# A change to a kernel

A Trainium2 kernel in Tile. Each change is traced through the code before it is run; then its result is given, and at the end why.

## The inputs

From the reference program:

~~~python
D_MODEL = 1024
BATCH = 1
SEQ = 2048
DEPTH = 1
CHUNK = 64
N_META = 16
D_CONV = D_MODEL // 2
N_SB_HEADS = 8
SB_HEAD_DIM = 64
D_SB = N_SB_HEADS * SB_HEAD_DIM
D_MIX = D_CONV + D_SB
CONV_WIDTH = 31
Q_BLOCK = 128
D_IN_PROJ = 3 * D_CONV + 4 * D_SB
RMS_EPS = 1e-6
LN_EPS = 1e-5
kernel_name = "hymba_conformer_stickbreaking_trunk"
_drawn_inputs = setup_inputs
def setup_inputs(seed: int = 0) -> dict:
    key = jax.random.key(seed)
    ks = jax.random.split(key, 12)
    f32 = jnp.float32
    nrm = lambda k, shape, s: jax.random.normal(k, shape, f32) * s
    return {
        "x": nrm(ks[0], (BATCH, SEQ, D_MODEL), 1.0),
        "meta_tokens": nrm(ks[1], (N_META, D_MODEL), 1.0),
        "pre_norm_g": 1.0 + nrm(ks[2], (DEPTH, D_MODEL), 0.02),
        "post_norm_g": 1.0 + nrm(ks[3], (DEPTH, D_MODEL), 0.02),
        "w_in": nrm(ks[4], (DEPTH, D_MODEL, D_IN_PROJ), D_MODEL ** -0.5),
        "conv_w": nrm(ks[5], (DEPTH, CONV_WIDTH, D_CONV), CONV_WIDTH ** -0.5),
        "conv_b": nrm(ks[6], (DEPTH, D_CONV), 0.02),
        "conv_ln_g": 1.0 + nrm(ks[7], (DEPTH, D_CONV), 0.02),
        "conv_ln_b": nrm(ks[8], (DEPTH, D_CONV), 0.02),
        "w_pw2": nrm(ks[9], (DEPTH, D_CONV, D_CONV), D_CONV ** -0.5),
        "b_pw2": nrm(ks[10], (DEPTH, D_CONV), 0.02),
        "w_out": nrm(ks[11], (DEPTH, D_MIX, D_MODEL), D_MIX ** -0.5),
    }
def setup_inputs(seed=0):
    import zlib
    import numpy as np
    out = dict(_drawn_inputs(seed))
    spreads = {}
    factors = {'post_norm_g': 4.248,
     'conv_b': 3.023,
     'conv_ln_g': 4.783,
     'conv_ln_b': 5.923,
     'b_pw2': 3.341}
    for name, (base, spread) in spreads.items():
        noise = np.random.default_rng([zlib.crc32(name.encode()), seed]).standard_normal(out[name].shape)
        drawn = base * np.exp(spread * noise) if base else spread * noise
        out[name] = __import__('jax').numpy.asarray(drawn.astype(out[name].dtype))
    for name, factor in factors.items():
        out[name] = (out[name] * factor).astype(out[name].dtype)
    return out
~~~

## The kernel

This version passes the check below. Parts that the changes do not touch are left out, as marked.

~~~python
from contextlib import ExitStack, nullcontext
import numpy as np
import concourse.bass as bass
import concourse.tile as tile
from concourse import mybir
from concourse._compat import with_exitstack
from concourse.masks import make_identity
F32 = mybir.dt.float32
F32R = mybir.dt.float32r
BF16 = mybir.dt.bfloat16
AF = mybir.ActivationFunctionType
ALU = mybir.AluOpType
PSUM = bass.MemoryType.PSUM
DRAM = bass.MemoryType.DRAM
P = 128
D = 1024
KD = D // P
SEQ = 2048
NM = 16
TC = 512
NCH = SEQ // TC
NTB = TC // P
CC = 512
NJ = CC // P
NH = 8
HD = 64
CW = 31
HIST = CW - 1
NPROJ = 3584
OC = 256
MS = NM + 1
SCALE = HD ** -0.5
EV, WR, WH, BE, PR = 6, 2, 4, 8, 5
AHEAD, BEHIND = 1.0, 0.5
URGENT = 0
EARLY = 6
FL = 24
LAG = 3
SHARE = (1.0, 1.0, 1.0, 1.0)
PRE = 2
BANKS = {"mm": 2, "T": 5, "av": 1}
G_A, G_B, G_CG, G_Q, G_K, G_V, G_SG = (4 * i for i in range(7))
@with_exitstack
def trunk(ctx: ExitStack, tc: tile.TileContext, x, meta, cpack, post_g, w_in, w_pw2, w_out, out):
    nc = tc.nc
    const = ctx.enter_context(tc.tile_pool(name="const", bufs=1))
    sb = ctx.enter_context(tc.tile_pool(name="sb", bufs=1))
    ps = ctx.enter_context(tc.tile_pool(name="ps", bufs=1, space=PSUM))
    dr = ctx.enter_context(tc.tile_pool(name="dr", bufs=1, space=DRAM))
    def T(tag, shape, bufs, dt=F32):
        return sb.tile(shape, dt, tag=tag, name=tag, bufs=bufs)
    def PT(tag, shape):
        bufs = BANKS[tag]
        return ps.tile(shape, F32, tag=tag, name=tag, bufs=bufs)
    ident = const.tile([P, P], F32, name="ident")
    make_identity(nc, ident)
    cp = const.tile([P, NJ * CW + KD + 4 * NJ], F32, name="cp")
    cw = cp[:, 0 : NJ * CW].rearrange("p (j w) -> p j w", w=CW)
    o = NJ * CW
    preg = cp[:, o : o + KD]
    o += KD
    convb = cp[:, o : o + NJ]
    lng = cp[:, o + NJ : o + 2 * NJ]
    lnb = cp[:, o + 2 * NJ : o + 3 * NJ]
    bpw = cp[:, o + 3 * NJ : o + 4 * NJ]
    nhalf = const.tile([P, 1], F32, name="nhalf")
    nc.gpsimd.memset(nhalf, -0.5)
    tri = const.tile([P, P], F32, name="tri")
    nc.gpsimd.memset(tri, 0.0)
    zero = nc.gpsimd.to_reg(0.0)
    one = nc.gpsimd.to_reg(1.0)
# ... lines 72 to 74 left out
    zcol = const.tile([P, 1], F32, name="zcol")
    nc.gpsimd.memset(zcol, 0.0)
    vm = const.tile([P, 2, NJ, P], F32R, name="vm")
    km = const.tile([P, 2, NJ, 2 * NM], F32R, name="km")
    zt = const.tile([P, TC], F32, name="zt")
    cm = const.tile([P, NTB, NH, MS], F32, name="cm")
    sgm = const.tile([P, NTB, NH, MS], F32, name="sgm")
    ct = [const.tile([P, HIST + TC], F32, name=f"ct{j}") for j in range(NJ)]
    def clear():
        for j in range(NJ):
            nc.gpsimd.memset(ct[j][:, 0 : HIST - NM], 0.0)
        nc.gpsimd.memset(km.bitcast(F32), 0.0)
        nc.gpsimd.memset(vm.bitcast(F32), 0.0)
        nc.gpsimd.memset(cm, 0.0)
        nc.gpsimd.memset(sgm, 0.0)
    kscr = dr.tile([NH, 2, HD, NM + SEQ], F32, name="kscr")
    qscr = dr.tile([NH, 2, HD, NM + SEQ], F32, name="qscr")
    vscr = dr.tile([NJ, NM + SEQ, 2 * P], F32, name="vscr")
    sscr = dr.tile([NCH, NJ, P, TC], F32, name="sscr")
    gscr = dr.tile([NCH, NJ, P, TC], F32, name="gscr")
    u_now = []
    xs = {}
    mark = {}
    def behind(what):
        return tc.issue_after(mark[what].ins) if what in mark else nullcontext()
    def rstd_of(acc, n, eps, rows=P, cols=1):
        v = T("st1", [P, cols], 4)
        nc.gpsimd.tensor_scalar(v[:rows], acc[:rows], 1.0 / n, eps, op0=ALU.mult, op1=ALU.add)
        r = T("st2", [P, cols], 4)
        nc.gpsimd.tensor_tensor(
            r[:rows], v[:rows], nhalf[:rows].to_broadcast([rows, cols]), op=ALU.pow
        )
        return r
    def ev():
        return T("ev", [P, NM + TC], EV)
    def sumsq(t, rows=P):
        junk = T("ev", [P, D], EV, BF16)
        acc = T("st0", [P, 1], 4)
        nc.scalar.activation(junk[:rows], t, AF.Square, accum_out=acc[:rows])
        return acc
    def split(y, hi, lo, eng=nc.gpsimd):
        nc.scalar.activation(hi, y, AF.Copy)
        eng.tensor_tensor(lo, y, hi.bitcast(F32), op=ALU.subtract)
    def specs():
        def proj_specs():
            for j in range(NJ):
                yield w_in, (G_B + j) * P, 0, KD
                yield w_in, (G_A + j) * P, 0, KD
            for g in (G_K, G_V, G_Q):
                for j in range(NJ):
                    yield w_in, (g + j) * P, 0, KD
        def out_specs(k0, k1):
            for n in range(0, D, OC):
                yield w_out, n, k0, k1
        yield from proj_specs()
        for c in range(NCH):
            if c > 0:
                yield from out_specs(0, KD)
            for j in range(NJ):
                yield w_in, (G_SG + j) * P, 0, KD
            for j in range(NJ):
                yield w_in, (G_CG + j) * P, 0, KD
            for j in range(NJ):
                yield w_pw2, j * P, 0, NJ
            if c + 1 < NCH:
                yield from proj_specs()
        yield from out_specs(0, KD - 1)
    def slabs():
        for w, n0, ka, kb in specs():
            step, cols = (2, OC) if w is w_out else (4, P)
            parts = []
            for k0 in range(ka, kb, step):
                k1 = min(k0 + step, kb)
                raw, hi, lo = (
                    T(n, [P, step, cols], bufs, dt)[:, : k1 - k0]
                    for n, bufs, dt in (("wr", WR, F32), ("wh", WH, F32R), ("wl", WH, F32R))
                )
                nc.sync.dma_start(
                    raw, w[k0 * P : k1 * P, n0 : n0 + cols].rearrange("(k p) n -> p k n", p=P)
                )
                late = w is not w_in or n0 // P in range(G_CG, G_CG + NJ)
                split(raw, hi, lo, nc.vector if late else nc.gpsimd)
                parts.append((hi, lo))
            yield (w, n0), parts
    slab_iter = slabs()
    ready = []
    def weights(w, n0):
        key, parts = ready.pop()
        assert key[0] is w and key[1] == n0
        nxt = next(slab_iter, None)
        if nxt is not None:
            ready.append(nxt)
        return parts
    def mm3(pt, w, mh, ml, nk):
        for k in range(nk):
            h, l = (t[:, k % 4, :] for t in w[k // 4])
            nc.tensor.matmul(pt, h, mh(k), start=(k == 0), stop=False)
            nc.tensor.matmul(pt, h, ml(k), start=False, stop=False)
            nc.tensor.matmul(pt, l, mh(k), start=False, stop=(k == nk - 1))
            if k % 2 and k < nk - 1:
                yield 1.32
    def segs(c, with_meta):
        if c == 0 and with_meta:
            h = (NM + TC) // 2
            return [(0, h), (h, h)]
        return [(NM, TC)]
    def new_u():
        u_now[:] = [T(n, [P, KD, NM + TC], 1, F32R) for n in ("uh", "ul")]
    def meta_in():
        uh, ul = u_now
        m = T("q2", [P, D], 2)[:NM]
        nc.sync.dma_start(m, meta)
        nc.sync.dma_start(cp, cpack)
        load_in(0)
        r = rstd_of(sumsq(m, NM), D, 1e-6, NM)
        nc.vector.tensor_scalar(m, m, r[:NM], None, op0=ALU.mult)
        pt = PT("T", [P, KD, NM])
        for k in range(KD):
            nc.tensor.transpose(pt[:, k, :], m[:, k * P : (k + 1) * P], ident[:NM, :NM])
        t = ev()[:, : KD * NM].rearrange("p (k n) -> p k n", n=NM)
        nc.vector.tensor_tensor(
            t, pt, preg.unsqueeze(2).to_broadcast([P, KD, NM]), op=ALU.mult
        )
        hi = uh[:, :, 0:NM]
        nc.scalar.activation(hi, t, AF.Copy)
        nc.vector.tensor_tensor(ul[:, :, 0:NM], t, hi.bitcast(F32), op=ALU.subtract)
    def load_in(c):
        t = T("tok", [P, NTB, D], 1)
        for tb in range(NTB):
            nc.sync.dma_start(t[:, tb], x[c * TC + tb * P : c * TC + (tb + 1) * P, :])
        xs[c] = t
    def norm_in(c):
        rs = []
        with behind("act"):
            for tb in range(NTB):
                rs.append(rstd_of(sumsq(xs[c][:, tb]), D, 1e-6))
        with behind("dve"):
            for tb in range(NTB):
                t = xs[c][:, tb]
                nc.vector.tensor_scalar(t, t, rs[tb], None, op0=ALU.mult)
    def turn_in(c):
        t = xs[c]
        if c:
            new_u()
        uh, ul = u_now
        for k in range(KD):
            pt = PT("T", [P, TC])
            for tb in range(NTB):
                nc.tensor.transpose(
                    pt[:, tb * P : (tb + 1) * P], t[:, tb, k * P : (k + 1) * P], ident
                )
            g = preg[:, k : k + 1]
            nc.scalar.activation(uh[:, k, NM:], pt, AF.Copy, scale=g)
            nc.vector.scalar_tensor_tensor(
                ul[:, k, NM:], pt, g, uh[:, k, NM:].bitcast(F32), op0=ALU.mult, op1=ALU.subtract
            )
            yield 0.43
    def proj(c, g, evac, with_meta):
        w = weights(w_in, g * P)
        uh, ul = u_now
        for o, n in segs(c, with_meta):
            pt = PT("mm", [P, TC])
            for i, t in enumerate(mm3(
                pt[:, :n], w,
                lambda k: uh[:, k, o : o + n], lambda k: ul[:, k, o : o + n], KD,
            )):
                if i == 1 and later:
                    later.pop(0)()
                    t += 0.5
                yield t
            evac(pt[:, :n], o, n)
            yield 1.32
    def qk_proj(c, g, scr, with_meta):
        for j in range(NJ):
            o0 = 0 if (with_meta and c == 0) else NM
            hi = T("ehl", [P, NM + TC], 3, F32R)
            lo = T("ehl", [P, NM + TC], 3, F32R)
            def ev_qk(pt, o, n):
                nc.scalar.activation(hi[:, o : o + n], pt, AF.Copy)
                nc.vector.tensor_tensor(
                    lo[:, o : o + n], pt, hi[:, o : o + n].bitcast(F32), op=ALU.subtract
                )
            yield from proj(c, g + j, ev_qk, with_meta)
            for i, t in ((0, hi), (1, lo)):
                nc.sync.dma_start(
                    scr[2 * j : 2 * j + 2, i, :, c * TC + o0 : (c + 1) * TC + NM],
                    t[:, o0:].bitcast(F32),
                )
            if g == G_Q:
                later.append(lambda hi=hi, lo=lo, j=j: meta_scores(j, hi, lo))
    def meta_scores(j, hi, lo):
        pt = PT("mm", [P, TC])
        zp = pt[: 2 * NM]
        nc.tensor.matmul(zp, km[:, 0, j, :], hi[:, NM:], start=True, stop=False)
        nc.tensor.matmul(zp, km[:, 0, j, :], lo[:, NM:], start=False, stop=False)
        nc.tensor.matmul(zp, km[:, 1, j, :], hi[:, NM:], start=False, stop=True)
        nc.scalar.activation(zt[2 * j * NM : 2 * (j + 1) * NM], zp, AF.Copy)
    def in_proj(c):
        base = HIST - NM
        for j in range(NJ):
            sgb = ev()
            if c > 0:
                nc.vector.tensor_copy(ct[j][:, 0:HIST], ct[j][:, TC : TC + HIST])
            def ev_b(pt, o, n):
                nc.scalar.activation(sgb[:, o : o + n], pt, AF.Sigmoid)
            def ev_a(pt, o, n):
                nc.vector.tensor_tensor(
                    ct[j][:, base + o : base + o + n], pt, sgb[:, o : o + n], op=ALU.mult
                )
            yield from proj(c, G_B + j, ev_b, True)
            yield from proj(c, G_A + j, ev_a, True)
        yield from qk_proj(c, G_K, kscr, True)
        for j in range(NJ):
            vt = ev()
            def ev_v(pt, o, n):
                nc.scalar.activation(vt[:, o : o + n], pt, AF.Copy)
            yield from proj(c, G_V + j, ev_v, True)
            def split_v(vt_rows, rows, t0, nb, j=j):
                pt = PT("T", [P, NTB, 2, HD])
                for b in range(nb):
                    nc.tensor.transpose(
                        pt[:rows, b].rearrange("p h d -> p (h d)"),
                        vt_rows[:, b * rows : (b + 1) * rows], ident,
                    )
                for b in range(0, nb, 2):
                    n = min(2, nb - b)
                    vv = T("ehl", [P, 2, 4, HD], 3, F32R)
                    hi, lo = vv[:rows, 0:n, 0::3, :], vv[:rows, 0:n, 1:3, :]
                    src = pt[:rows, b : b + n]
                    nc.scalar.activation(hi, src, AF.Copy)
                    nc.vector.tensor_tensor(lo, src, hi.bitcast(F32), op=ALU.subtract)
                    t1 = t0 + b * rows
                    nc.sync.dma_start(
                        vscr[j, t1 : t1 + n * rows, :].rearrange("(b p) d -> p b d", p=rows),
                        vv[:rows, 0:n].rearrange("p b k d -> p b (k d)").bitcast(F32),
                    )
            if c == 0:
                split_v(vt[:, 0:NM], NM, 0, 1)
            later.append(lambda vt=vt, f=split_v: f(vt[:, NM:], P, NM + c * TC, NTB))
        if c == 0:
            while later:
                later.pop(0)()
            for h in range(NH):
                e, j = h % 2, h // 2
                rows = slice(e * HD, (e + 1) * HD)
                for i in range(2):
                    nc.sync.dma_start(
                        km[rows, i, j, e * NM : (e + 1) * NM].bitcast(F32), kscr[h, i, :, 0:NM]
                    )
                    blk = (0 if i == 0 else 1) if e == 0 else (3 if i == 0 else 2)
                    nc.sync.dma_start(
                        vm[h * NM : (h + 1) * NM, i, j, rows].bitcast(F32),
                        vscr[j, 0:NM, blk * HD : (blk + 1) * HD],
                    )
        yield from qk_proj(c, G_Q, qscr, False)
    def sb_gate(c):
        for j in range(NJ):
            def ev_g(pt, o, n):
                sg = ev()[:, :TC]
                nc.scalar.activation(sg, pt, AF.Sigmoid)
                nc.vector.tensor_tensor(sg, pt, sg, op=ALU.mult)
                nc.sync.dma_start(gscr[c, j], sg)
            yield from proj(c, G_SG + j, ev_g, False)
    later = []
    todo = []
    parts = []
    keep = {}
    def conv(c):
        accs = []
        for j in range(NJ):
            acc = T("acc", [P, TC], 4)
            nc.vector.tensor_scalar(
                acc, ct[j][:, 0:TC], cw[:, j, 0:1], convb[:, j : j + 1], op0=ALU.mult, op1=ALU.add
            )
            for w in range(1, CW):
                nc.vector.scalar_tensor_tensor(
                    acc, ct[j][:, w : w + TC], cw[:, j, w : w + 1], acc, op0=ALU.mult, op1=ALU.add
                )
            accs.append(acc)
        return accs
    def conv_norm(c, accs, sw):
        xh = []
        for tb in range(NTB):
            pt = PT("T", [P, CC])
            for j in range(NJ):
                nc.tensor.transpose(
                    pt[:, j * P : (j + 1) * P], accs[j][:, tb * P : (tb + 1) * P], ident
                )
            st = T("bst", [P, 6], 2)
            nc.vector.bn_stats(st, pt)
            mv = T("bmv", [P, 2], 2)
            nc.vector.bn_aggr(mv, st)
            r = rstd_of(mv[:, 1:2], 1, 1e-5)
            xt = T("mixc", [P, CC], 8)
            nc.vector.tensor_scalar(xt, pt, mv[:, 0:1], None, op0=ALU.subtract)
            nc.vector.tensor_scalar(xt, xt, r, None, op0=ALU.mult)
            xh.append(xt)
# ... lines 372 to 393 left out
    def conv_gate(c, gates):
        for j in range(NJ):
            gate = T("mixc", [P, TC], 8)
            def ev_g(pt, o, n):
                nc.scalar.activation(gate, pt, AF.Sigmoid)
                nc.vector.tensor_tensor(gate, pt, gate, op=ALU.mult)
            yield from proj(c, G_CG + j, ev_g, False)
            gates.append(gate)
# ... lines 402 to 415 left out
    def braid(one, two, n, first=0):
        for i, w in enumerate(two):
            yield w
            if i < first:
                continue
            for _ in range(n):
                w = next(one, None)
                if w is not None:
                    yield w
        yield from one
    def attention(c, mixs):
        heads = {}
        def load_q(h):
            q2 = T("q2", [P, 2, TC], 2, F32R)
            for i in range(2):
                for half in range(2):
                    nc.sync.dma_start(
                        q2[half * HD : (half + 1) * HD, i, :].bitcast(F32),
                        qscr[h, i, :, NM + c * TC : NM + (c + 1) * TC],
                    )
            heads[h] = dict(q2=q2, prev=[None] * NTB)
        def load_k(h, kc):
            s0 = NM + kc * TC
            kk = T("kk", [P, TC], 2, F32R)
            nc.sync.dma_start(
                kk.bitcast(F32), kscr[h, :, :, s0 : s0 + TC].rearrange("l d s -> (l d) s")
            )
            return kk
        def load_v(h, kc):
            s0, e = NM + kc * TC, h % 2
            vk = T("vk", [P, NTB, P], 2, F32R)
            nc.sync.dma_start(
                vk.bitcast(F32),
                vscr[h // 2, s0 : s0 + TC, e * P : (e + 1) * P].rearrange(
                    "(b p) d -> p b d", p=P
                ),
            )
            return vk
# ... lines 454 to 527 left out
        def finish(h):
            m = (h % 2) * HD
            l = HD - m
            av = heads[h]["av"]
            last = c == NCH - 1 and h >= EARLY
            tmp = keep["s"] if last else ev()[:, :TC]
            nc.scalar.activation(tmp[m : m + HD], av[l : l + HD], AF.Copy)
            nc.vector.tensor_tensor(tmp[m : m + HD], av[m : m + HD], tmp[m : m + HD], op=ALU.add)
            if not last:
                nc.sync.dma_start(sscr[c, h // 2, m : m + HD], tmp[m : m + HD])
            del heads[h]
        order = [(h, kc) for h in range(NH) for kc in range(c, -1, -1)]
        load_q(0)
        kk = load_k(*order[0])
# ... lines 542 to 593 left out
    def meta_keys(c, h0, h1, mixs):
        hs = slice(h0, h1)
        part = h1 - h0 < NH
# ... lines 597 to 609 left out
        yield 0.2, True
        pt = PT("T", [P, TC])
        for r in range(NTB):
            nc.tensor.transpose(
                pt[:, r * P : (r + 1) * P], bm[:, r].rearrange("p h s -> p (h s)"), ident
            )
        if part:
            ah = T("ehl", [P, TC], 3, F32R)
            al = T("ehl", [P, TC], 3, F32R)
        else:
            ah = T("ah", [P, TC], 3, F32R)
            al = T("al", [P, TC], 3, F32R)
        nc.scalar.activation(ah, pt, AF.Copy)
        nc.vector.tensor_tensor(al, pt, ah.bitcast(F32), op=ALU.subtract)
        yield 0.43, True
        for j in range(h0 // 2, h1 // 2):
            if h0:
                gt, sr = keep["gate"], keep["s"]
            else:
                gt = ev()[:, :TC]
                nc.sync.dma_start(gt, gscr[c, j])
                sr = ev()[:, :TC]
                nc.sync.dma_start(sr, sscr[c, j])
            pj = PT("T", [P, TC])
            nc.tensor.matmul(pj, vm[:, 0, j, :], ah, start=True, stop=False)
            nc.tensor.matmul(pj, vm[:, 0, j, :], al, start=False, stop=False)
            nc.tensor.matmul(pj, vm[:, 1, j, :], ah, start=False, stop=True)
            nc.vector.tensor_tensor(sr, pj, sr, op=ALU.add)
            nc.vector.tensor_tensor(sr, sr, gt, op=ALU.mult)
            hi = T("mixs", [P, TC], 8, F32R)
            lo = T("mixs", [P, TC], 8, F32R)
            split(sr, hi, lo, nc.vector if h0 else nc.gpsimd)
            mixs.append((hi, lo))
            yield 0.66, True
    def out_products(w, mix, ks, half):
        bank = PT("mm", [P, 2, OC])
        for i, k in enumerate(ks):
            wh, wl = (t[:, i % 2, :] for t in w[i // 2])
            for b in range(2):
                tb = 2 * half + b
                mh, ml = (t[:, tb * P : (tb + 1) * P] for t in mix[k])
                o = bank[:, b, :]
                nc.tensor.matmul(o, mh, wh, start=(i == 0 and b == 0), stop=False)
                nc.tensor.matmul(o, mh, wl, start=False, stop=False)
                nc.tensor.matmul(o, ml, wh, start=False, stop=(i == len(ks) - 1 and b == 1))
            if i % 2:
                yield 1.36
        yield bank
    def out_part(y, mix, mixs):
        while len(mixs) < NJ - 1:
            yield None
        mix = mix + mixs
        for qn in range(D // OC):
            w = weights(w_out, qn * OC)
            for i in range(2):
                for b in out_products(w, mix, range(KD - 1), i):
                    if isinstance(b, float):
                        yield b
                nc.scalar.activation(
                    y[:, 2 * i : 2 * i + 2, qn * OC : (qn + 1) * OC], b, AF.Copy
                )
                yield 0.68
    def out_last(y, mh, ml):
        for tb in range(NTB):
            sq = T("sq2", [P, 2], 2)
            for i in range(2):
                wh, wl = keep["w", i]
                o = PT(("mm", "T")[i], [P, TC])
                h, l = (t[:, tb * P : (tb + 1) * P] for t in (mh, ml))
                nc.tensor.matmul(o, h, wh, start=True, stop=False)
                nc.tensor.matmul(o, h, wl, start=False, stop=False)
                nc.tensor.matmul(o, l, wh, start=False, stop=True)
                t = y[:, tb, i * TC : (i + 1) * TC]
                nc.vector.tensor_tensor(t, t, o, op=ALU.add)
                junk = T("ev", [P, TC], EV, BF16)
                nc.scalar.activation(junk, t, AF.Square, accum_out=sq[:, i : i + 1])
                eng = nc.vector if i else nc.gpsimd
                eng.tensor_tensor(t, t, keep["pg"][:, i], op=ALU.mult)
            ss = T("ss", [P, 1], 2)
            nc.gpsimd.tensor_tensor(ss, sq[:, 0:1], sq[:, 1:2], op=ALU.add)
            r = rstd_of(ss, D, 1e-6)
            for i in range(2):
                cols = slice(i * TC, (i + 1) * TC)
                xr = keep[i, tb]
                nc.vector.scalar_tensor_tensor(
                    xr, y[:, tb, cols], r, xr, op0=ALU.mult, op1=ALU.add
                )
                t0 = (NCH - 1) * TC + tb * P
                nc.sync.dma_start(out[t0 : t0 + P, cols], xr)
    def out_proj(c, mix):
        y = T("tok", [P, NTB, D], 1)
        sq = T("sq", [P, NTB, D // OC], 2)
        for qn in range(D // OC):
            w = weights(w_out, qn * OC)
            cols = slice(qn * OC, (qn + 1) * OC)
            pg = T("pg", [P, 1, OC], 1)
            nc.sync.dma_start(pg[:, 0], post_g[:, cols].to_broadcast([P, OC]))
            for i in range(2):
                for b in out_products(w, mix, range(KD), i):
                    if isinstance(b, float):
                        yield b
                t = y[:, 2 * i : 2 * i + 2, cols]
                for tb in range(2):
                    junk = T("junk", [P, OC], 1, BF16)
                    nc.scalar.activation(
                        junk, b[:, tb], AF.Square,
                        accum_out=sq[:, 2 * i + tb, qn : qn + 1],
                    )
                nc.vector.tensor_tensor(t, b, pg.to_broadcast([P, 2, OC]), op=ALU.mult)
        ss = T("ss", [P, NTB], 2)
        nc.vector.tensor_reduce(ss, sq, axis=mybir.AxisListType.X, op=ALU.add)
        rs = rstd_of(ss, D, 1e-6, P, NTB)
        xr = {}
        def fetch(i):
            for tb in range(NTB):
                xr[tb] = ev()[:, :512]
                nc.sync.dma_start(
                    xr[tb], x[c * TC + tb * P : c * TC + (tb + 1) * P, i * 512 : i * 512 + 512]
                )
        def add(i):
            cols = slice(i * 512, i * 512 + 512)
            for tb in range(NTB):
                nc.vector.scalar_tensor_tensor(
                    xr[tb], y[:, tb, cols], rs[:, tb : tb + 1], xr[tb], op0=ALU.mult, op1=ALU.add
                )
                nc.sync.dma_start(out[c * TC + tb * P : c * TC + (tb + 1) * P, cols], xr[tb])
        fetch(0)
        todo.append(lambda: (add(0), fetch(1)))
        todo.append(lambda: add(1))
    def chain(*gens):
        for g in gens:
            yield from g
    def merge(main, mw, fill, fw):
        dm = df = 0.0
        left = True
        while True:
            with tc.high_priority(URGENT):
                w, slack = next(main, (None, None))
            if w is None:
                break
            dm += w
            while left and df < dm * fw / mw + (AHEAD if slack else -BEHIND):
                w = next(fill, "end")
                if w == "end":
                    left = False
                elif w is None:
                    break
                else:
                    df += w
        for _ in fill:
            pass
    accs = {}
    mixc = [[] for _ in range(NCH)]
    mixs = [[] for _ in range(NCH)]
    def tail(c):
        sw, gates = [], []
        if c + 1 < NCH:
            while len(todo) < 2:
                todo.append(lambda: None)
            todo.append(lambda: load_in(c + 1))
            todo.append(lambda: None)
            todo.append(lambda: norm_in(c + 1))
        yield from sb_gate(c)
        yield from braid(conv_gate(c, gates), conv_norm(c, accs[c], sw), 2)
        turn = turn_in(c + 1) if c + 1 < NCH else iter(())
        yield from braid(turn, conv_out(c, sw, gates, mixc[c]), 2, 3)
    def later_part(c):
        parts.append(T("tok", [P, NTB, D], 1))
        for i in range(D // TC):
            raw = T("wr", [P, TC], WR)
            hi, lo = (T("acc", [P, TC], 4, F32R) for _ in range(2))
            nc.sync.dma_start(raw, w_out[(KD - 1) * P :, i * TC : (i + 1) * TC])
            split(raw, hi, lo, nc.vector)
            keep["w", i] = hi, lo
        a, b = (T(n, [P, KD, NM + TC], 1)[:, :, :TC] for n in ("uh", "ul"))
        keep["s"], keep["gate"] = a[:, 0], a[:, 1]
        nc.sync.dma_start(a[:, 1], gscr[c, NJ - 1])
        keep["pg"] = a[:, 2:4]
        nc.sync.dma_start(
            a[:, 2:4], post_g.rearrange("o (i n) -> o i n", n=TC).to_broadcast([P, 2, TC])
        )
        for i in range(2):
            for tb in range(NTB):
                t = b[:, 4 * i + tb]
                nc.sync.dma_start(
                    t, x[c * TC + tb * P : c * TC + (tb + 1) * P, i * TC : (i + 1) * TC]
                )
                keep[i, tb] = t
        yield from out_part(parts[0], mixc[c], mixs[c])
    with tc.manual_schedule(engines={nc.tensor.engine}):
        new_u()
        clear()
        meta_in()
        norm_in(0)
        ready.append(next(slab_iter))
        ti, ip = turn_in(0), in_proj(0)
        for k in range(KD):
            next(ti)
            if k > 2 and k % 2:
                next(ip)
        for _ in chain(ti, ip):
            pass
        accs[0] = conv(0)
        for c in range(NCH):
            fill, fw = [], 0.0
            if c > 0:
                fill.append(out_proj(c - 1, mixc[c - 1] + mixs[c - 1]))
                fw += 46
            fill.append(tail(c))
            fw += 58
            if c + 1 < NCH:
                fill.append(in_proj(c + 1))
                fw += 112
            else:
                fill.append(later_part(c))
                fw += FL
            aw = NH * (0.5 + 3.5 + 5.2 * c) + 3
            fill = chain(*fill)
            for _ in range(PRE):
                next(fill)
            while later:
                later.pop(0)()
            merge(attention(c, mixs[c]), aw, fill, fw * SHARE[c])
            if c + 1 < NCH:
                accs[c + 1] = conv(c + 1)
        out_last(parts[0], *mixs[-1][-1])
def kernel(**inputs):
    import concourse.bacc as _bacc
    from concourse.bass_utils import run_bass_kernel_spmd as _run
    f = {n: np.asarray(a) for n, a in inputs.items()}
    cols = lambda a: a.reshape(-1, P).T
    cw = f["conv_w"][0].T.reshape(NJ, P, CW).transpose(1, 0, 2).reshape(P, NJ * CW)
    arrays = {
        "x": np.ascontiguousarray(f["x"][0]),
        "meta": np.ascontiguousarray(f["meta_tokens"]),
        "cpack": np.ascontiguousarray(
            np.concatenate(
                [cw, cols(f["pre_norm_g"])]
                + [cols(f[n]) for n in ("conv_b", "conv_ln_g", "conv_ln_b", "b_pw2")],
                axis=1,
            )
        ),
        "post_g": np.ascontiguousarray(f["post_norm_g"]),
        "w_in": np.ascontiguousarray(f["w_in"][0]),
        "w_pw2": np.ascontiguousarray(f["w_pw2"][0]),
        "w_out": np.ascontiguousarray(f["w_out"][0]),
    }
    nc = _bacc.Bacc("TRN2", target_bir_lowering=False, num_devices=1)
    aps = {
        n: nc.dram_tensor(n, a.shape, F32, kind="ExternalInput").ap() for n, a in arrays.items()
    }
    out = nc.dram_tensor("out", (SEQ, D), F32, kind="ExternalOutput").ap()
    with tile.TileContext(nc) as tc:
        trunk(tc, out=out, **aps)
    res = _run(nc, [arrays], core_ids=[0])
    return res.results[0]["out"].reshape(1, SEQ, D)
~~~

## The check

Each version is built for the chip and then run in the instruction-level simulator with its race detector on. The run must end, and the outputs must be finite and agree with the reference within bounds. A version can fail by a data race, a semaphore race, a deadlock, NaN or inf, wrong values, a read of memory that it has not written, or a refusal by the build. The simulator fills memory that was never written with NaN and refuses most reads of bytes that still belong to an earlier tile. Tile gives a tile its slot at its first write; tiles of one tag take their slots in the order in which the code first writes them, while other ready work may be reordered; a deadlock over slots is found when the kernel is built. The race detector takes semaphore waits and drains, with what follows from them, as order. Queue order serves between TensorE's matmuls and transposes, except in the row-tile case below; on another engine it does not order a compute instruction's write after an earlier compute instruction's read, whatever the distance. It also counts as data races, when nothing orders them, two engines on one PSUM bank and 32-partition quadrant, reads included; two matmuls from different row tiles of one tiling mode into one bank and quadrant; and two Pool instructions in which different Q7 cores both read or both write the same 16 partitions, the cores being counted from each operand's start partition. A wait on an engine's compute instruction covers its earlier compute instructions. Most reads of SBUF or PSUM bytes last written under another tensor's name are refused, padding included.

## Change 1, to the kernel above

~~~diff
--- before.py
+++ after.py
@@ -36,6 +36,7 @@
 EARLY = 6
 FL = 24
 LAG = 3
+WARM = 20, 8, 10
 SHARE = (1.0, 1.0, 1.0, 1.0)
 PRE = 2
 BANKS = {"mm": 2, "T": 5, "av": 1}
@@ -116,32 +117,37 @@
         nc.scalar.activation(hi, y, AF.Copy)
         eng.tensor_tensor(lo, y, hi.bitcast(F32), op=ALU.subtract)
     def specs():
-        def proj_specs():
+        def cols(g):
             for j in range(NJ):
-                yield w_in, (G_B + j) * P, 0, KD
-                yield w_in, (G_A + j) * P, 0, KD
-            for g in (G_K, G_V, G_Q):
-                for j in range(NJ):
-                    yield w_in, (g + j) * P, 0, KD
+                yield w_in, (g + j) * P, P, 0, KD
+        def proj_specs(c):
+            for j in range(NJ):
+                yield w_in, (G_B + j) * P, P, 0, KD
+                yield w_in, (G_A + j) * P, P, 0, KD
+            yield from cols(G_K)
+            if c == 0:
+                yield from cols(G_V)
+            else:
+                for n in range(0, NJ * P, OC):
+                    yield w_in, G_V * P + n, OC, 0, KD
+            yield from cols(G_Q)
         def out_specs(k0, k1):
             for n in range(0, D, OC):
-                yield w_out, n, k0, k1
-        yield from proj_specs()
+                yield w_out, n, OC, k0, k1
+        yield from proj_specs(0)
         for c in range(NCH):
             if c > 0:
                 yield from out_specs(0, KD)
+            yield from cols(G_SG)
+            yield from cols(G_CG)
             for j in range(NJ):
-                yield w_in, (G_SG + j) * P, 0, KD
-            for j in range(NJ):
-                yield w_in, (G_CG + j) * P, 0, KD
-            for j in range(NJ):
-                yield w_pw2, j * P, 0, NJ
+                yield w_pw2, j * P, P, 0, NJ
             if c + 1 < NCH:
-                yield from proj_specs()
+                yield from proj_specs(c + 1)
         yield from out_specs(0, KD - 1)
     def slabs():
-        for w, n0, ka, kb in specs():
-            step, cols = (2, OC) if w is w_out else (4, P)
+        for w, n0, cols, ka, kb in specs():
+            step = 4 * P // cols
             parts = []
             for k0 in range(ka, kb, step):
                 k1 = min(k0 + step, kb)
@@ -180,6 +186,10 @@
         return [(NM, TC)]
     def new_u():
         u_now[:] = [T(n, [P, KD, NM + TC], 1, F32R) for n in ("uh", "ul")]
+    def warm(n):
+        pt = PT("mm", [P, P])
+        for _ in range(n):
+            nc.tensor.transpose(pt, ident, ident)
     def meta_in():
         uh, ul = u_now
         m = T("q2", [P, D], 2)[:NM]
@@ -189,6 +199,7 @@
         r = rstd_of(sumsq(m, NM), D, 1e-6, NM)
         nc.vector.tensor_scalar(m, m, r[:NM], None, op0=ALU.mult)
         pt = PT("T", [P, KD, NM])
+        warm(WARM[0])
         for k in range(KD):
             nc.tensor.transpose(pt[:, k, :], m[:, k * P : (k + 1) * P], ident[:NM, :NM])
         t = ev()[:, : KD * NM].rearrange("p (k n) -> p k n", n=NM)
@@ -220,6 +231,8 @@
         for k in range(KD):
             pt = PT("T", [P, TC])
             for tb in range(NTB):
+                if c == 0 and k == 0:
+                    warm(WARM[1] if tb else WARM[2])
                 nc.tensor.transpose(
                     pt[:, tb * P : (tb + 1) * P], t[:, tb, k * P : (k + 1) * P], ident
                 )
@@ -233,12 +246,13 @@
         w = weights(w_in, g * P)
         uh, ul = u_now
         for o, n in segs(c, with_meta):
-            pt = PT("mm", [P, TC])
+            turns.append(None)
+            pt = PT("T" if early and len(turns) % 2 else "mm", [P, TC])
             for i, t in enumerate(mm3(
                 pt[:, :n], w,
                 lambda k: uh[:, k, o : o + n], lambda k: ul[:, k, o : o + n], KD,
             )):
-                if i == 1 and later:
+                if i == 2 and later:
                     later.pop(0)()
                     t += 0.5
                 yield t
@@ -284,11 +298,40 @@
             yield from proj(c, G_B + j, ev_b, True)
             yield from proj(c, G_A + j, ev_a, True)
         yield from qk_proj(c, G_K, kscr, True)
+        if c == 0:
+            yield from first_values()
+        else:
+            yield from values(c)
+        yield from qk_proj(c, G_Q, qscr, False)
+    def store_values(src, rows, j, t0):
+        n = src.shape[1]
+        vv = T("ehl", [P, 2, 4, HD], 3, F32R)
+        hi, lo = vv[:rows, 0:n, 0::3, :], vv[:rows, 0:n, 1:3, :]
+        nc.scalar.activation(hi, src, AF.Copy)
+        nc.vector.tensor_tensor(lo, src, hi.bitcast(F32), op=ALU.subtract)
+        nc.sync.dma_start(
+            vscr[j, t0 : t0 + n * rows, :].rearrange("(b p) d -> p b d", p=rows),
+            vv[:rows, 0:n].rearrange("p b k d -> p b (k d)").bitcast(F32),
+        )
+    def values(c):
+        u = [tuple(t[:, k, NM:] for t in u_now) for k in range(KD)]
+        for g in range(NJ * P // OC):
+            w = weights(w_in, G_V * P + g * OC)
+            for i in range(2):
+                for b in out_products(w, u, range(KD), i):
+                    if isinstance(b, float):
+                        yield b
+                for j in range(OC // P):
+                    store_values(
+                        b[:, :, j * P : (j + 1) * P].rearrange("p b (h d) -> p b h d", d=HD),
+                        P, g * OC // P + j, NM + c * TC + 2 * i * P,
+                    )
+    def first_values():
         for j in range(NJ):
             vt = ev()
             def ev_v(pt, o, n):
                 nc.scalar.activation(vt[:, o : o + n], pt, AF.Copy)
-            yield from proj(c, G_V + j, ev_v, True)
+            yield from proj(0, G_V + j, ev_v, True)
             def split_v(vt_rows, rows, t0, nb, j=j):
                 pt = PT("T", [P, NTB, 2, HD])
                 for b in range(nb):
@@ -297,36 +340,23 @@
                         vt_rows[:, b * rows : (b + 1) * rows], ident,
                     )
                 for b in range(0, nb, 2):
-                    n = min(2, nb - b)
-                    vv = T("ehl", [P, 2, 4, HD], 3, F32R)
-                    hi, lo = vv[:rows, 0:n, 0::3, :], vv[:rows, 0:n, 1:3, :]
-                    src = pt[:rows, b : b + n]
-                    nc.scalar.activation(hi, src, AF.Copy)
-                    nc.vector.tensor_tensor(lo, src, hi.bitcast(F32), op=ALU.subtract)
-                    t1 = t0 + b * rows
-                    nc.sync.dma_start(
-                        vscr[j, t1 : t1 + n * rows, :].rearrange("(b p) d -> p b d", p=rows),
-                        vv[:rows, 0:n].rearrange("p b k d -> p b (k d)").bitcast(F32),
-                    )
-            if c == 0:
-                split_v(vt[:, 0:NM], NM, 0, 1)
-            later.append(lambda vt=vt, f=split_v: f(vt[:, NM:], P, NM + c * TC, NTB))
-        if c == 0:
-            while later:
-                later.pop(0)()
-            for h in range(NH):
-                e, j = h % 2, h // 2
-                rows = slice(e * HD, (e + 1) * HD)
-                for i in range(2):
-                    nc.sync.dma_start(
-                        km[rows, i, j, e * NM : (e + 1) * NM].bitcast(F32), kscr[h, i, :, 0:NM]
-                    )
-                    blk = (0 if i == 0 else 1) if e == 0 else (3 if i == 0 else 2)
-                    nc.sync.dma_start(
-                        vm[h * NM : (h + 1) * NM, i, j, rows].bitcast(F32),
-                        vscr[j, 0:NM, blk * HD : (blk + 1) * HD],
-                    )
-        yield from qk_proj(c, G_Q, qscr, False)
+                    store_values(pt[:rows, b : min(b + 2, nb)], rows, j, t0 + b * rows)
+            later.append(lambda vt=vt, f=split_v: f(vt[:, 0:NM], NM, 0, 1))
+            later.append(lambda vt=vt, f=split_v: f(vt[:, NM:], P, NM, NTB))
+        later.append(load_meta)
+    def load_meta():
+        for h in range(NH):
+            e, j = h % 2, h // 2
+            rows = slice(e * HD, (e + 1) * HD)
+            for i in range(2):
+                nc.sync.dma_start(
+                    km[rows, i, j, e * NM : (e + 1) * NM].bitcast(F32), kscr[h, i, :, 0:NM]
+                )
+                blk = (0 if i == 0 else 1) if e == 0 else (3 if i == 0 else 2)
+                nc.sync.dma_start(
+                    vm[h * NM : (h + 1) * NM, i, j, rows].bitcast(F32),
+                    vscr[j, 0:NM, blk * HD : (blk + 1) * HD],
+                )
     def sb_gate(c):
         for j in range(NJ):
             def ev_g(pt, o, n):
@@ -336,6 +366,8 @@
                 nc.sync.dma_start(gscr[c, j], sg)
             yield from proj(c, G_SG + j, ev_g, False)
     later = []
+    turns = []
+    early = [True]
     todo = []
     parts = []
     keep = {}
@@ -638,10 +670,10 @@
             nc.vector.tensor_tensor(sr, sr, gt, op=ALU.mult)
             hi = T("mixs", [P, TC], 8, F32R)
             lo = T("mixs", [P, TC], 8, F32R)
-            split(sr, hi, lo, nc.vector if h0 else nc.gpsimd)
+            split(sr, hi, lo, nc.vector if j == NJ - 1 else nc.gpsimd)
             mixs.append((hi, lo))
             yield 0.66, True
-    def out_products(w, mix, ks, half):
+    def out_products(w, mix, ks, half, whole=True):
         bank = PT("mm", [P, 2, OC])
         for i, k in enumerate(ks):
             wh, wl = (t[:, i % 2, :] for t in w[i // 2])
@@ -651,7 +683,7 @@
                 o = bank[:, b, :]
                 nc.tensor.matmul(o, mh, wh, start=(i == 0 and b == 0), stop=False)
                 nc.tensor.matmul(o, mh, wl, start=False, stop=False)
-                nc.tensor.matmul(o, ml, wh, start=False, stop=(i == len(ks) - 1 and b == 1))
+                nc.tensor.matmul(o, ml, wh, start=False, stop=(whole and i == len(ks) - 1 and b == 1))
             if i % 2:
                 yield 1.36
         yield bank
@@ -659,43 +691,80 @@
         while len(mixs) < NJ - 1:
             yield None
         mix = mix + mixs
-        for qn in range(D // OC):
-            w = weights(w_out, qn * OC)
+        for n in range(0, D, OC):
+            last = n == D - OC
+            w = weights(w_out, n)
             for i in range(2):
-                for b in out_products(w, mix, range(KD - 1), i):
+                part = out_products(w, mix, range(KD - 1), i, not last)
+                if last and i == 1:
+                    keep["rest"] = part
+                    return
+                for b in part:
                     if isinstance(b, float):
                         yield b
-                nc.scalar.activation(
-                    y[:, 2 * i : 2 * i + 2, qn * OC : (qn + 1) * OC], b, AF.Copy
-                )
+                if last:
+                    keep["o"] = b
+                else:
+                    nc.scalar.activation(y[:, 2 * i : 2 * i + 2, n : n + OC], b, AF.Copy)
                 yield 0.68
     def out_last(y, mh, ml):
-        for tb in range(NTB):
-            sq = T("sq2", [P, 2], 2)
-            for i in range(2):
-                wh, wl = keep["w", i]
-                o = PT(("mm", "T")[i], [P, TC])
-                h, l = (t[:, tb * P : (tb + 1) * P] for t in (mh, ml))
-                nc.tensor.matmul(o, h, wh, start=True, stop=False)
-                nc.tensor.matmul(o, h, wl, start=False, stop=False)
-                nc.tensor.matmul(o, l, wh, start=False, stop=True)
-                t = y[:, tb, i * TC : (i + 1) * TC]
-                nc.vector.tensor_tensor(t, t, o, op=ALU.add)
-                junk = T("ev", [P, TC], EV, BF16)
-                nc.scalar.activation(junk, t, AF.Square, accum_out=sq[:, i : i + 1])
-                eng = nc.vector if i else nc.gpsimd
-                eng.tensor_tensor(t, t, keep["pg"][:, i], op=ALU.mult)
-            ss = T("ss", [P, 1], 2)
-            nc.gpsimd.tensor_tensor(ss, sq[:, 0:1], sq[:, 1:2], op=ALU.add)
-            r = rstd_of(ss, D, 1e-6)
-            for i in range(2):
-                cols = slice(i * TC, (i + 1) * TC)
-                xr = keep[i, tb]
-                nc.vector.scalar_tensor_tensor(
-                    xr, y[:, tb, cols], r, xr, op0=ALU.mult, op1=ALU.add
-                )
-                t0 = (NCH - 1) * TC + tb * P
-                nc.sync.dma_start(out[t0 : t0 + P, cols], xr)
+        def products(o, tb, wh, wl, start, stop):
+            h, l = (t[:, tb * P : (tb + 1) * P] for t in (mh, ml))
+            nc.tensor.matmul(o, h, wh, start=start, stop=False)
+            nc.tensor.matmul(o, h, wl, start=False, stop=False)
+            nc.tensor.matmul(o, l, wh, start=False, stop=stop)
+        def square(src, acc):
+            junk = T("ev", [P, TC], EV, BF16)[:, : src.shape[1]]
+            nc.scalar.activation(junk, src, AF.Square, accum_out=acc)
+        pg = keep["pg"]
+        edge = TC + OC
+        def pair(i):
+            os = [], []
+            sq, rs = T("sq2", [P, 2, 3], 2), []
+            w0, w1 = keep["w", 0], keep["w", 1]
+            for b in range(2):
+                o = PT("T", [P, TC])
+                products(o, 2 * i + b, *w0, True, True)
+                os[b].append(o)
+                o = PT("T", [P, OC])
+                products(o, 2 * i + b, *(t[:, 0:OC] for t in w1), True, True)
+                os[b].append(o)
+                if b == 0:
+                    for e in range(2):
+                        o = keep["o"][:, e]
+                        products(o, 2 * i + e, *(t[:, OC:] for t in w1), False, e == 1)
+                os[b].append(keep["o"][:, b])
+            for b in range(2):
+                yt = y[:, 2 * i + b]
+                a, b1, b2 = os[b]
+                nc.vector.tensor_tensor(yt[:, 0:TC], yt[:, 0:TC], a, op=ALU.add)
+                square(yt[:, 0:TC], sq[:, b, 0:1])
+                nc.gpsimd.tensor_tensor(yt[:, 0:TC], yt[:, 0:TC], pg[:, 0], op=ALU.mult)
+                nc.vector.tensor_tensor(yt[:, edge:], b2, pg[:, 1, OC:], op=ALU.mult)
+                nc.vector.tensor_tensor(yt[:, TC:edge], yt[:, TC:edge], b1, op=ALU.add)
+                square(yt[:, TC:edge], sq[:, b, 1:2])
+                square(b2, sq[:, b, 2:3])
+            for b in range(2):
+                yt = y[:, 2 * i + b]
+                ss = T("ss", [P, 1], 2)
+                nc.vector.tensor_reduce(ss, sq[:, b], axis=mybir.AxisListType.X, op=ALU.add)
+                rs.append(rstd_of(ss, D, 1e-6))
+                nc.vector.tensor_tensor(
+                    yt[:, TC:edge], yt[:, TC:edge], pg[:, 1, 0:OC], op=ALU.mult
+                )
+            for b in range(2):
+                tb = 2 * i + b
+                for h in range(2):
+                    xr, cols = keep["x"][:, 2 * tb + h], slice(h * TC, (h + 1) * TC)
+                    nc.vector.scalar_tensor_tensor(
+                        xr, y[:, tb, cols], rs[b], xr, op0=ALU.mult, op1=ALU.add
+                    )
+                    t0 = (NCH - 1) * TC + tb * P
+                    nc.sync.dma_start(out[t0 : t0 + P, cols], xr)
+        pair(0)
+        for o in keep["rest"]:
+            keep["o"] = o
+        pair(1)
     def out_proj(c, mix):
         y = T("tok", [P, NTB, D], 1)
         sq = T("sq", [P, NTB, D // OC], 2)
@@ -788,13 +857,13 @@
         nc.sync.dma_start(
             a[:, 2:4], post_g.rearrange("o (i n) -> o i n", n=TC).to_broadcast([P, 2, TC])
         )
-        for i in range(2):
-            for tb in range(NTB):
-                t = b[:, 4 * i + tb]
-                nc.sync.dma_start(
-                    t, x[c * TC + tb * P : c * TC + (tb + 1) * P, i * TC : (i + 1) * TC]
-                )
-                keep[i, tb] = t
+        keep["x"] = b
+        for tb in range(NTB):
+            t0 = c * TC + tb * P
+            nc.sync.dma_start(
+                b[:, 2 * tb : 2 * tb + 2],
+                x[t0 : t0 + P].rearrange("p (i n) -> p i n", n=TC),
+            )
         yield from out_part(parts[0], mixc[c], mixs[c])
     with tc.manual_schedule(engines={nc.tensor.engine}):
         new_u()
@@ -810,6 +879,7 @@
         for _ in chain(ti, ip):
             pass
         accs[0] = conv(0)
+        early.clear()
         for c in range(NCH):
             fill, fw = [], 0.0
             if c > 0:
@@ -832,7 +902,8 @@
             merge(attention(c, mixs[c]), aw, fill, fw * SHARE[c])
             if c + 1 < NCH:
                 accs[c + 1] = conv(c + 1)
-        out_last(parts[0], *mixs[-1][-1])
+        with tc.manual_schedule(engines={nc.vector.engine, nc.scalar.engine, nc.gpsimd.engine}):
+            out_last(parts[0], *mixs[-1][-1])
 def kernel(**inputs):
     import concourse.bacc as _bacc
     from concourse.bass_utils import run_bass_kernel_spmd as _run
~~~

### Trace

1. Hunks in diff order.
 - `WARM`: a constant.
 - `specs`/`slabs`: entries gain a width. For c>0 the V columns come as two 256-wide slabs, with `step = 4 * P // cols`; tags wr, wh, wl.
 - `warm`: identity transposes into an "mm" bank.
 - `proj`: `turns` picks tag "T" or "mm" while `early` holds, and the pop of `later` moves from i==1 to i==2.
 - `in_proj`: V becomes `first_values` (c=0) or `values` (c>0). `store_values` uses tag ehl. The split closures and `load_meta` go onto `later`, and the `while later` drain before G_Q is removed.
 - `meta_keys`: the engine choice of the split.
 - `out_products`/`out_part`/`out_last`: the last 256 columns stay in PSUM through `keep["o"]` and `keep["rest"]`, and the tail is done in pairs.
 - `later_part`: x is loaded in four DMAs.
 - Main: `early.clear()`, and a manual schedule around `out_last`.

2. Slab order and shape. For w_in at P columns, step = 4 and the tile is [P,4,128]. For 256 columns, step = 2 and the tile is [P,2,256]; both are 512 elements. `values` asks for `G_V * P + g * OC`, which matches `G_V * P + n` for n = 0 and 256. `out_products` reads `w[i // 2]` and `i % 2`, so K=8 uses four parts. w_pw2 gets step 4 and one part of four. The assert in `weights` closes this.

3. `warm`: does it read unwritten bytes? It reads `ident`, which `make_identity` writes, and writes `pt`, which nobody reads. Outputs are [128,128] fp32 in one bank, all from TensorE. Nothing wrong here.

4. `mm3` with nk=8 yields where `k % 2 and k < nk - 1`, so at k=1, 3 and 5, with i = 0, 1, 2. The pop at i==2 is therefore reached once per segment. With c=0 and meta there are two segments of 264, so two pops per projection. Without meta there is one segment, so one pop.

5. Contents of `later` in `first_values`:
 - V0: the list is empty, so no pops. Then the meta split 0 and main split 0 are appended (2).
 - V1: 2 popped, 2 appended. V2 and V3 the same.
 - After V3: [meta split 3, main split 3]. Then `later.append(load_meta)` makes 3.
 The old code emptied the list here with `while later: later.pop(0)()`. The new code does not.

6. G_Q for c=0 (`with_meta` False), one pop each:
 - Q0 pops meta split 3, then appends ms0 (`meta_scores` on hi0, lo0).
 - Q1 pops main split 3, appends ms1.
 - Q2 pops `load_meta`, appends ms2.
 - Q3 pops ms0, appends ms3.
 Is km loaded before its first use? `load_meta` comes before ms0 in the FIFO, and every kscr and vscr store it reads was written before it in code order. The data order closes. What changed is distance: ms0 used to run inside Q1, before Q1's evacuation, and now runs inside Q3.

7. What does that distance do to the slots of "ehl"? `hi = T("ehl", [P, NM + TC], 3, F32R)` and the same for lo: three slots, two tiles per Q projection. First writes in code order from Q0 are hi0, lo0 (Q0's evacuation), vvA, vvB (main split 3, inside Q1), hi1, lo1 (Q1's evacuation), hi2, lo2, and so on. hi0 and lo0 are still to be read by ms0:
~~~python
nc.tensor.matmul(zp, km[:, 0, j, :], hi[:, NM:], start=True, stop=False)
nc.tensor.matmul(zp, km[:, 0, j, :], lo[:, NM:], start=False, stop=False)
~~~
 So two slots are held. vvA, vvB and hi1 pass in turn through the third, each freed by its store, but hi1 is also wanted by ms1 and stays. lo1 then needs a slot freed by hi0 or lo0, and that needs ms0. It is written by
~~~python
nc.vector.tensor_tensor(
    lo[:, o : o + n], pt, hi[:, o : o + n].bitcast(F32), op=ALU.subtract
)
~~~
 which also reads Q1's `pt`. Q1's bank therefore stays taken until ms0's matmuls are done.

8. Can TensorE reach ms0 with that bank taken? TensorE is under `manual_schedule(engines={nc.tensor.engine})`, so its instructions keep code order: Q2's, then Q3's first six k (18 matmuls), then ms0. Which tag does each use? `turns` gains one entry per segment: B and A give 8 × 2 = 16, K gives 8, V gives 8, so 32 before Q. Q0 has len 33, odd, "T". Q1 has 34, "mm". Q2 has 35, "T". Q3 has 36, "mm". `early` is cleared only after all of `in_proj(0)`, so the alternation holds here.
 "mm" has 2 banks. Q1 holds one, stuck on lo1. Q3 takes the other, and its group is unfinished when ms0 is called: the k=6 and k=7 matmuls follow ms0 on TensorE, and its evacuation follows those. ms0 begins with `pt = PT("mm", [P, TC])`, a third live "mm" tile.

9. The cycle closes: ms0 waits for an "mm" bank. Q1's bank waits for lo1's write. That write waits for an ehl slot, which waits for ms0's reads. Q3's bank waits for matmuls behind ms0. Q2's bank is a "T" one and is no help. Reordering on VectorE or ScalarE does not help either, since tiles of a tag take slots in the order of the code's first writes, and hi2, lo2 come after lo1. Every edge is a printed line.

10. Would another parity escape? If Q1 used "T", Q2 would hold an "mm" bank until lo2, which waits on ms1. The c=0 SG projection, with `early` cleared, would hold the other through the two PRE steps, and ms1 asks for a third. This is not needed for the finding, but shows it does not hang on the count of 32.

11. Remaining places.
 - `values`, c>0: bank [P,2,256] fp32 is 2 KiB; `start` only at i=0, b=0 clears the whole bank's bits, and b=1 overwrites where the bits are clear, as the Trainium skill's PSUM page on `first_mm` describes. In `store_values` src is [P,2,2,64], matching hi `0::3` and lo `1:3`; one PSUM input each.
 - For c>0 V adds nothing to `later`, so each ms runs in the next Q, before its evacuation, and ehl is free in time.
 - `out_last`: `keep["o"]` continues its bank with start False, so partial sums from the first seven k stay. `keep["rest"]` is started between the pairs and reuses that bank's tag after pair 0's readers. `b2` is the only PSUM operand of its instructions, and Pool's operands are y, pg and small tiles, all SBUF.
 - x load: `b[:, 2 * tb : 2 * tb + 2]` takes [P,2,512] and agrees with `keep["x"][:, 2 * tb + h]`.
 - The attention body is left out; its use of "mm" and "T" is not guessed at. It comes later than the cycle.

12. Weighing: the data order of the deferred loads holds and the tail looks sound. The slot cycle in Q1 to Q3 of chunk 0 is met first and on every schedule that keeps TensorE's order. The forecast is that the scheduler finds no slot and the build reports a deadlock.

Verdict before the run: it deadlocks (chance of passing: 5 in 100).

### Result

The version deadlocked.

~~~text
DeadlockException: Deadlock detected!
Tile pg_4650 (needed by I-4651, InstDMACopy from kernel.py::775) is waiting for a slot of tag 'pg' (without tag= or offset=, a tile's tag is its name) of pool 'sb' (bufs=1); all of that tag's slots are held by pg_4403.
Tile kk_1937 (needed by I-1938, InstDMACopy from kernel.py::472) is waiting for a slot of tag 'kk' (without tag= or offset=, a tile's tag is its name) of pool 'sb' (bufs=2); all of that tag's slots are held by kk_1809, kk_1818.
Tile vk_2165 (needed by I-2166, InstDMACopy from kernel.py::479) is waiting for a slot of tag 'vk' (without tag= or offset=, a tile's tag is its name) of pool 'sb' (bufs=2); all of that tag's slots are held by vk_1811, vk_1930.
Tile ehl_1458 (needed by I-1510, InstTensorTensor from kernel.py::268) is waiting for a slot of tag 'ehl' (without tag= or offset=, a tile's tag is its name) of pool 'sb' (bufs=3); all of that tag's slots are held by ehl_1408, ehl_1409, ehl_1457.
Tile wh_1771 (needed by I-1774, InstActivation from kernel.py::117) is waiting for a slot of tag 'wh' (without tag= or offset=, a tile's tag is its name) of pool 'sb' (bufs=4); all of that tag's slots are held by wh_1522, wh_1591, wh_1597, wh_1765.
Tile mm_1621 (needed by I-1622, InstMatmult from kernel.py::282) is waiting for a slot of tag 'mm' (without tag= or offset=, a tile's tag is its name) of pool 'ps' (bufs=2); all of that tag's slots are held by mm_1471, mm_1602.
Tile wr_1877 (needed by I-1880, InstDMACopy from kernel.py::158) is waiting for a slot of tag 'wr' (without tag= or offset=, a tile's tag is its name) of pool 'sb' (bufs=2); all of that tag's slots are held by wr_1770, wr_1871.
Tile q2_1932 (needed by I-1933, InstDMACopy from kernel.py::464) is waiting for a slot of tag 'q2' (without tag= or offset=, a tile's tag is its name) of pool 'sb' (bufs=2); all of that tag's slots are held by q2_1804, q2_1813.
[cut]
~~~

## Trying a fix

Steps 6 to 9 found this: `ehl_1458` is lo1, blocked by hi0, lo0 and hi1 (1408, 1409, 1457); `mm_1621` is ms0's, blocked by Q1's `mm_1471` and Q3's `mm_1602`. The repair runs all three leftovers inside Q0, so Q1 pops ms0, yet they stay deferred.

~~~diff
--- before.py
+++ after.py
@@ -344,5 +344,6 @@
             later.append(lambda vt=vt, f=split_v: f(vt[:, 0:NM], NM, 0, 1))
             later.append(lambda vt=vt, f=split_v: f(vt[:, NM:], P, NM, NTB))
-        later.append(load_meta)
+        rest = later + [load_meta]
+        later[:] = [lambda: [f() for f in rest]]
     def load_meta():
         for h in range(NH):
~~~

Q0 pops one entry that runs both splits of V3 and `load_meta`; Q1, Q2 and Q3 then pop ms0, ms1 and ms2 before their own evacuations, and ms3 goes in the drain after `PRE`. The "ehl" slots free in time and no third "mm" tile is needed. Q0 and the splits hold three "T" banks of five. The remaining risk is a second fault in the rewritten tail or its held "mm" bank beside the left-out attention lines. Chance of passing: 81 in 100.

The patched version passed the check.

The run confirms that running both V3 splits and `load_meta` in Q0's single pop ends the slot cycle, and that the rewritten tail passes the check; the patched version was not run on a chip. The patch cures the fault. It gives up only the spreading of the three entries over Q0, Q1 and Q2. Draining `later` ahead of G_Q is another place to mend, but it gives up the deferral of those three entries.

## Why change 1 failed

The deciding rule is in the code and the message: a slot returns only after its tile's last access, read or write, and TensorE keeps code order under `manual_schedule`. Before the change, the `while later` loop emptied the list ahead of G_Q, so the first `meta_scores` was popped in Q1, before Q1's evacuation asked for `ehl` slots, and while Q1 held the only unfinished "mm" group.

On a chip. The build stops while the instructions are being ordered, so no program exists and nothing reaches a chip.

The trace in hindsight. The forecast was right, and steps 5 to 9 decided it: three entries after V3, `turns` at 32 before Q, Q1 and Q3 on "mm", 18 matmuls before the pop.

One false step: step 11 says for c>0 "each ms runs in the next Q, before its evacuation". Only the first three do; the fourth has no next Q and is run by the `while later` loop after the `PRE` steps. Nothing in the finding rests on it. Step 7's list of first writes also leaves one out: the meta split that step 6 has Q0 pop writes an `ehl` tile before hi0. Its store frees that slot, so the cycle is unchanged.

Step 10's other parity checks out from the code: Q2 and the SG projection would hold both banks (not run). Attention was left open in step 11 as unprinted. The patched version keeps `values`, `out_last`, the four x loads and the alternation of `proj` between "T" and "mm", and it passes, which settles them for the check.

To carry over. When a change stops draining a queue of deferred work that is popped at fixed points, count the backlog and find the point at which each entry now runs. Then count the slots its inputs hold until then, and the banks held when it asks for one on an engine kept in code order.
